# Transformer layers with prompt attention, paged-cache decode, convolution and feed-forward

A Trainium2 kernel in raw Bass, and a series of changes to it. Each change is traced through the code, then its result is given.

The attention part runs over pairs of heads; pair `i` also scores the key pages of sample `i` and sums the value pages of sample `i - 1`. The sync queue loads weights, key pages (four slots of `kpage`) and value pages (two slots of `vpage`). ScalarE makes high parts and exponentials, GpSimd the weights' low parts and most key-page products, TensorE the products and transposes, and VectorE the reductions, maxima and normalising. Each pair has eight score steps, whose `probs` buffers alternate by step parity and are transposed in groups of 1, 2, 3, 4, 1, 2, 3, 4. Semaphores alone order the engines; each `Count` object tracks a wait value, and `counted_loop` carries it across trips.

## The inputs

The reference program's inputs, by name, type and shape:

~~~text
x_prompt: float32 [1, 1024, 1024]
x_sample: float32 [8, 1, 1024]
cache_k: float32 [1, 160, 128, 16, 64]
cache_v: float32 [1, 160, 128, 16, 64]
cache_logf: float32 [1, 160, 128, 16]
state_conv: float32 [1, 8, 2, 1024]
page_table: int32 [8, 16]
norm_mix: float32 [2, 1024]
norm_ffn: float32 [2, 1024]
w_ffn_in: float32 [2, 1024, 5632]
w_ffn_out: float32 [2, 2816, 1024]
norm_final: float32 [1024]
attn_w_qkvf: float32 [1, 1024, 3088]
attn_b_f: float32 [1, 16]
attn_w_o: float32 [1, 1024, 1024]
conv_w_in: float32 [1, 1024, 3072]
conv_kernel: float32 [1, 3, 1024]
conv_w_out: float32 [1, 1024, 1024]
~~~

## The kernel

This version passes the check below. Parts that the changes do not touch are left out, as marked.

~~~python
from contextlib import ExitStack, contextmanager
import concourse.bass as bass
from concourse import mybir
F32 = mybir.dt.float32
F32R = mybir.dt.float32r
BF16 = mybir.dt.bfloat16
I32 = mybir.dt.int32
ALU = mybir.AluOpType
ACT = mybir.ActivationFunctionType
X_AXIS = mybir.AxisListType.X
P = 128
NEG_INF = -1e30
RMS_EPS = 1e-6
class Count:
    def __init__(self, semaphore, step=1):
        self.sem, self.step, self.value, self.ups = semaphore, step, 0, 0
    def up(self):
        self.value = self.value + self.step
        self.ups += 1
        return self.value
@contextmanager
def counted_loop(engine, start, end, per):
    bases = {c: (c.value, c.ups) for c in per}
    with engine.Fori(start, end) as i:
        for c, n in per.items():
            c.value = (i - start) * (n * c.step) + c.value if start else i * (n * c.step) + c.value
        yield i
    for c, n in per.items():
        value, ups = bases[c]
        assert c.ups - ups == n, (c.sem, c.ups - ups, n)
        c.value = value + (end - start) * n * c.step
# ... lines 32 to 37 left out
):
    _, S, D = x_prompt.shape
    NSEQ = x_sample.shape[0]
    _, POOL, PAGE, H, DH = cache_k.shape
    NPG = page_table.shape[1]
    DFF = w_ffn_out.shape[1]
    T = S + NSEQ
    KT = D // P
    TT = S // P
    NB = 3
    TB = T // NB
    BANK = 512
    NPAIR = H // 2
    QS = DH ** -0.5
    NPAGES = NSEQ * NPG
    KSLOT, VSLOT = 4, 2
    HID = DFF // P
    CHUNKS = [6, 6, 5, 5]
# ... lines 56 to 70 left out
    x_spill = nc.dram_tensor("x_spill", [KT, P, T], F32, kind="Internal").ap()
    o_spill = nc.dram_tensor("o_spill", [KT, P, S], F32, kind="Internal").ap()
    q_spill = nc.dram_tensor("q_spill", [NSEQ, D], F32, kind="Internal").ap()
    def w_tile(w, row, kts, col):
        return w[row:row + kts * P, bass.ds(col, P)].rearrange("(k p) c -> p k c", p=P)
    ctx = ExitStack()
    with ctx:
        def sb(name, shape, dt, stack=ctx):
            return stack.enter_context(nc.sbuf_tensor(name, shape, dt))
        def sem(name):
            return ctx.enter_context(nc.semaphore(name))
        PS = ctx.enter_context(nc.psum_tensor("PS", [P, 8 * BANK], F32))
        def group(s):
            return PS[:, 3 * s * BANK:3 * (s + 1) * BANK].rearrange("p (b n) -> p b n", b=NB)[:, :, 0:TB]
        def bank(n, a=0, b=BANK):
            return PS[:, n * BANK + a:n * BANK + b]
        def blocks(ap):
            return ap.rearrange("p (b n) -> p b n", b=NB)
        RS_TAIL = 5 * BANK + 400
# ... lines 90 to 102 left out
        eps = sb("eps", [P, 1], F32)
        att = ExitStack()
        s_bias = sb("s_bias", [P, H, NPAGES], F32, att)
        s_new = sb("s_new", [P, NSEQ, H], F32, att)
        negcum = sb("negcum", [P, S], F32R, att)
        v_s = sb("v_s", [NSEQ, D], F32, att)
        ident_b = sb("ident_b", [P, P], BF16, att)
        mask_b = sb("mask_b", [P, P], BF16, att)
        sel_id = sb("sel_id", [P, H], F32, att)
        zeros = sb("zeros", [P, P], F32, att)
        pages_sb = sb("pages_sb", [1, NPAGES], I32, att)
        with ExitStack() as front:
            xtok = sb("xtok", [P, TT, D], F32, front)
            xsmp = sb("xsmp", [NSEQ, D], F32, front)
            vrow = sb("vrow", [24, D], F32, front)
            xf = [sb(f"xf{s}", [P, T], F32, front) for s in range(2)]
            sqt0 = sb("sqt0", [P, T], F32, front)
            sqs0 = sb("sqs0", [P, T], F32, front)
            hs = sb("hs", [P, KT, NSEQ], F32, front)
# ... lines 122 to 226 left out
        tkt = sem("tkt")
        tke = sem("tke")
        tkl = sem("tkl")
        ktd = sem("ktd")
        vtd = sem("vtd")
        seld = sem("seld")
        sd = sem("sd")
        mxd = sem("mxd")
        exd = sem("exd")
        pnd = sem("pnd")
        ptd = sem("ptd")
        pth = sem("pth")
        ptl = sem("ptl")
        pvd = sem("pvd")
        ocp = sem("ocp")
        oad = sem("oad")
        osp = sem("osp")
        kin = [sem(f"kin{n}") for n in range(KSLOT)]
        vin = [sem(f"vin{n}") for n in range(VSLOT)]
# ... lines 246 to 269 left out
        cvc = sem("cvc")
        yt = sem("yt")
        ytt = sem("ytt")
        yte = sem("yte")
        outs = sem("outs")
        NORMS = dict(mix0=0, mix1=1, ffn0=2, ffn1=3, final=4)
        TAP = 5
        PREV = 8
        steps16 = [(h, t) for h in range(2) for t in range(TT)]
        POOL_K = (1, 2, 4, 5, 6, 7, 8, 9, 10, 11, 12, 13, 14, 15)
        KEYS_IN_PROJECTION = 8
        S_OUT, S_SUM, S_MAX, S_SPREAD = 0, 256, 272, 400
        HQ = H // 4
        def ctr(*sems):
            return [Count(s) for s in sems]
        block = ctx.enter_context(nc.Block())
        @block.sync
        def _(sp):
            sp.dma_start(vrow[0:2, :], norm_mix).then_inc(vrow_in, 16)
# ... lines 289 to 297 left out
            wl = [Count(w_lod[s]) for s in range(2)]
            def load_w(s, src, kts=KT, cols=P, first=False):
                if not first:
                    sp.wait_ge(w_lod[s], wl[s].up())
                sp.dma_start(raw[s][:, 0:kts, 0:cols], src).then_inc(w_raw[s], 16)
            load_w(0, w_qkvf[:, 3 * D:3 * D + H].rearrange("(k p) c -> p k c", p=P), cols=H, first=True)
            load_w(1, w_tile(w_qkvf, 0, KT, D), first=True)
            NSEG = 3 * D // 256
            for n in range(NSEG):
# ... lines 307 to 313 left out
                sp.dma_start(wseg[n % 2][:, :, :],
                             w_qkvf[:, n * 256:(n + 1) * 256].rearrange("(k p) c -> p k c", p=P)).then_inc(wsg[n % 2], 16)
            sp.wait_ge(sme, NSEG)
            sp.dma_start(q_spill, q_s[:, :]).then_inc(qsp, 16)
# ... lines 318 to 325 left out
            sp.wait_ge(out0, 64)
            sp.wait_ge(qsp, 16)
            sp.wait_ge(xsp[0], 16 * KT // 2)
            sp.wait_ge(xsp[1], 16 * KT // 2)
            sp.wait_ge(misc_in, 48)
            kf, vf = ctr(kfr, vfr)
            def page_id(n):
                return sp.value_load(pages_sb[0:1, bass.ds(n, 1)], min_val=0, max_val=POOL - 1)
            def load_k(i, g, fresh):
                if not fresh:
                    sp.wait_ge(kfr, kf.up())
                src = k_pages[bass.ds(page_id(i * NPG + g), 1), :, :].rearrange("a p n -> p (a n)")
                sp.dma_start(kpage[:, g % KSLOT, :], src).then_inc(kin[g % KSLOT], 16)
            def load_v(b, g, fresh):
                if not fresh:
                    sp.wait_ge(vfr, vf.up())
                src = v_pages[bass.ds(page_id(b * NPG + g), 1), :, :].rearrange("a p n -> p (a n)")
                sp.dma_start(vpage[:, g % VSLOT, :], src).then_inc(vin[g % VSLOT], 16)
            def pair(i, first=False, v_fresh=False, last=False):
                if first:
                    sp.dma_start(q_bc[:, :], q_spill[0:1, :].to_broadcast([P, D])).then_inc(qbi, 16)
                load_w(0, w_tile(w_qkvf, 0, KT, i * P + 2 * D))
                if not first:
                    sp.wait_ge(kfr, kf.value + KSLOT)
                    sp.dma_start(q_bc[:, :], q_spill[bass.ds(i, 1), :].to_broadcast([P, D])).then_inc(qbi, 16)
                for g in range(KEYS_IN_PROJECTION):
                    load_k(i, g, first and g < KSLOT)
                    if g == 3 and not first:
                        load_v(i - 1, 0, v_fresh)
                        load_v(i - 1, 1, v_fresh)
                for n in range(16):
                    if n % 2 == 0 and n // 2 < NPG - KEYS_IN_PROJECTION:
                        load_k(i, KEYS_IN_PROJECTION + n // 2, False)
                    if n >= 2 and not first:
                        load_v(i - 1, n, False)
                    if n == 0:
                        load_w(1, w_tile(w_o, 0, KT, P) if last else w_tile(w_qkvf, 0, KT, i * P + (P + D)))
                    if n == 4:
                        load_w(0, w_tile(w_o, 0, KT, 0) if last else w_tile(w_qkvf, 0, KT, i * P + P))
            pair(0, first=True)
            pair(1, v_fresh=True)
            with counted_loop(sp, 2, NPAIR - 1, {wl[0]: 2, wl[1]: 1, kf: 16, vf: 16}) as i:
                pair(i)
            pair(NPAIR - 1, last=True)
            for n in range(NPG):
                load_v(NPAIR - 1, n, False)
            sp.wait_ge(osp, 16 * NPAIR)
            sp.wait_ge(sa9, NSEQ)
            sp.wait_ge(ktd, 16 * NPAIR)
            sp.wait_ge(vtd, 16 * NPAIR)
            for m in range(KT):
                if m >= 2:
# ... lines 378 to 380 left out
            def out_loads(w, row, kts, first_pair=0):
                with counted_loop(sp, first_pair, KT // 2, {wl[0]: 1, wl[1]: 1}) as i:
                    load_w(0, w_tile(w, row, kts, i * (2 * P)), kts)
                    load_w(1, w_tile(w, row, kts, i * (2 * P) + P), kts)
            def ffn_loads(l):
                h0 = 0
                for n in CHUNKS:
                    with counted_loop(sp, 0, n, {wl[0]: 1, wl[1]: 1}) as j:
                        load_w(0, w_tile(w_in[l], 0, KT, j * P + h0 * P))
                        load_w(1, w_tile(w_in[l], 0, KT, j * P + (h0 * P + DFF)))
                    out_loads(w_out[l], h0 * P, n)
                    h0 += n
# ... lines 393 to 407 left out
        def _(gp):
            def own(ins, sem_=po):
                ins.then_inc(sem_, 1)
            steps = Count(po)
            def then(ins):
                ins.then_inc(po, 1)
                gp.wait_ge(po, steps.up())
            gp.memset(eps[:, :], RMS_EPS)
            then(gp.memset(ones[:, :], 1.0))
            gp.affine_select(out=ident[:, :], in_=ones[:, :], compare_op=ALU.is_equal, fill=0.0, base=0,
                             pattern=[[-1, P]], channel_multiplier=1).then_inc(cst, 1)
            then(gp.memset(mask_f[:, :], 0.0))
            gp.affine_select(out=mask_f[:, :], in_=mask_f[:, :], compare_op=ALU.is_ge, fill=NEG_INF, base=0,
                             pattern=[[-1, P]], channel_multiplier=1).then_inc(cst, 1)
            then(gp.affine_select(out=suffix[:, :], in_=ones[:, :], compare_op=ALU.is_ge, fill=0.0, base=0,
                                  pattern=[[-1, P]], channel_multiplier=1))
# ... lines 424 to 427 left out
            gp.affine_select(out=owner[:, :], in_=owner[:, :], compare_op=ALU.is_ge, fill=0.0, base=NPG - 1,
                             pattern=[[-1, P]], channel_multiplier=NPG).then_inc(cst, 1)
            then(gp.memset(sel_id[:, :], 0.0))
            for q in range(4):
                ins = gp.affine_select(out=sel_id[:, :], in_=sel_id[:, :], compare_op=ALU.not_equal, fill=1.0,
                                       base=-32 * q, pattern=[[-1, H]], channel_multiplier=1)
                if q < 3:
                    then(ins)
                else:
                    ins.then_inc(cst, 1)
            gp.memset(s_new[:, :, :], NEG_INF)
            gp.memset(zeros[:, :], 0.0).then_inc(cst, 1)
            gp.memset(negcum[:, :].bitcast(F32), 0.0).then_inc(cst, 1)
            gp.memset(w_hi[0][:, :, :].bitcast(F32), 0.0).then_inc(cst, 1)
            gp.wait_ge(misc_in, 48)
            wh = [Count(w_hid[s]) for s in range(2)]
            sq = Count(sqr)
            def low(s, kts=KT, cols=P):
                gp.wait_ge(w_hid[s], wh[s].up())
                gp.tensor_tensor(w_lo[s][:, 0:kts, 0:cols], raw[s][:, 0:kts, 0:cols],
                                 w_hi[s][:, 0:kts, 0:cols].bitcast(F32), ALU.subtract).then_inc(w_lod[s], 1)
            sums = Count(sqa)
            def add_squares(total, tile, first=False):
                gp.wait_ge(sqr, sq.up())
                if not first:
                    gp.wait_ge(sqa, sums.value)
                gp.tensor_tensor(total, total, tile, ALU.add).then_inc(sqa, 1)
                sums.up()
# ... lines 456 to 461 left out
                    low(1)
            gp.wait_ge(ftr, KT)
            gp.wait_ge(vec_t, 1)
            gp.indirect_dma_start(out=lf[:, :], out_offset=None, in_=logf_pages,
                                  in_offset=bass.IndirectOffsetOnAxis(ap=page_col[:, 0:1], axis=0)).then_inc(lf_in, 16)
            low(0)
            gp.wait_ge(ready, 1)
            kp = [Count(kin[n], 16) for n in range(KSLOT)]
            qb = Count(qbi, 16)
            def multiply(g):
                kp[g % KSLOT].up()
                if g in POOL_K:
                    gp.wait_ge(kin[g % KSLOT], kp[g % KSLOT].value)
                    gp.tensor_tensor(kpage[:, g % KSLOT, :], kpage[:, g % KSLOT, :], q_bc[:, :], ALU.mult)\
                      .then_inc(kml, 1)
            def pair(first):
                gp.wait_ge(qbi, qb.up())
                for g in range(4):
                    multiply(g)
                low(0)
                for g in range(4, KEYS_IN_PROJECTION):
                    multiply(g)
                for n in range(8):
                    multiply(KEYS_IN_PROJECTION + n)
                    if n == 1:
                        low(1)
                    if n == 5:
                        low(0)
            pair(True)
            with counted_loop(gp, 1, NPAIR, {qb: 1, wh[0]: 2, wh[1]: 1,
                                             **{kp[n]: 4 for n in range(KSLOT)}}) as i:
                pair(False)
            z3 = t2[:, 0:T]
            rsc = Count(rs)
            def out_lows(last=False, final=False):
                def turn(more=True):
                    for s in range(2):
                        if more:
                            low(s)
                        if final:
                            add_squares(z3, t3[:, :])
# ... lines 503 to 512 left out
            hi_c = Count(bhi)
            def ffn_lows(last):
                for c, n in enumerate(CHUNKS):
                    with counted_loop(gp, 0, n, {wh[0]: 1, wh[1]: 1, hi_c: 1}) as j:
# ... lines 517 to 519 left out
                        gp.tensor_tensor(b_lo[:, bass.ds(j, 1), :].rearrange("p a t -> p (a t)"), t1[:, :],
                                         b_hi[:, bass.ds(j, 1), :].rearrange("p a t -> p (a t)").bitcast(F32),
                                         ALU.subtract).then_inc(blo, 1)
                    end = c == len(CHUNKS) - 1
                    out_lows(last=last and end, final=end)
            hi_c.value = KT
            gp.wait_ge(oad, 8 * NPAIR)
            gp.wait_ge(sa9, NSEQ)
            out_lows(final=True)
# ... lines 529 to 537 left out
        def _(act):
# ... lines 539 to 542 left out
            def then(ins):
                ins.then_inc(ac, 1)
                act.wait_ge(ac, steps.up())
            def high(s, cols=P, fresh=False):
                act.wait_ge(w_raw[s], wr[s].up())
                if not fresh:
                    act.wait_ge(mm[s], done[s].up())
                act.activation(w_hi[s][:, :, 0:cols], raw[s][:, :, 0:cols], ACT.Copy).then_inc(w_hid[s], 1)
            act.wait_ge(x_in, 32)
            act.wait_ge(cst, 7)
            then(act.activation(sqt0[0:NSEQ, 0:D], xsmp[:, :], ACT.Square, accum_out=small[0:NSEQ, 0:1]))
            act.activation(small[0:NSEQ, 1:2], small[0:NSEQ, 0:1], ACT.Sqrt, bias=eps[0:NSEQ, :],
                           scale=1.0 / D).then_inc(rsm, 1)
            sa, fe, rd = ctr(sqa, fev, rs)
            def normed(m, x, norm, square_to):
                act.activation(a_hi[:, m, :] if isinstance(m, int) else
                               a_hi[:, bass.ds(m, 1), :].rearrange("p a t -> p (a t)"),
                               x, ACT.Copy, scale=vecs[:, m, NORMS[norm]:NORMS[norm] + 1] if isinstance(m, int) else
                               vecs[:, bass.ds(m, 1), NORMS[norm]:NORMS[norm] + 1].rearrange("p a o -> p (a o)"))\
                   .then_inc(ahi, 1)
                squares(x, square_to)
            def squares_free():
                act.wait_ge(sqa, sa.value)
            def squares(x, square_to):
                act.activation(square_to, x, ACT.Square).then_inc(sqr, 1)
                sa.up()
            def roots():
                act.wait_ge(rs, rd.up())
                act.activation(rinv[:, S:T], PS[:, RS_TAIL:RS_TAIL + NSEQ], ACT.Sqrt, bias=eps[:, :],
                               scale=1.0 / D).then_inc(rq, 1)
                act.activation(rinv[:, 0:S], PS[:, 6 * BANK:8 * BANK], ACT.Sqrt, bias=eps[:, :],
                               scale=1.0 / D).then_inc(rq, 1)
# ... lines 575 to 583 left out
            roots()
            high(0)
            act.wait_ge(fz, 1)
            then(act.activation(ge[:, :], gz[:, :], ACT.Abs))
            act.activation(ge[:, :], ge[:, :], ACT.Exp, scale=-1.0).then_inc(fa, 1)
            act.wait_ge(fz, 2)
            act.activation(gd[:, :], gw[:, :], ACT.Ln).then_inc(fa, 1)
            act.wait_ge(ready, 1)
            evc[0].up()
            tk, sdc, ptc, mx, pn, pv, s5, oac, kd, vd = ctr(tkt, sd, ptd, mxd, pnd, pvd, sa5, oad, ktd, vtd)
            kd.step = vd.step = 16
            ow = Count(osp, 16)
            plc = Count(ptl)
            def pair(i, first=False, sample=True):
                high(0)
                act.wait_ge(ev[0], evc[0].up())
                act.activation(q_hi[:, :], qv_raw[:, 0:S], ACT.Copy).then_inc(qkv_h, 1)
                act.wait_ge(ev[1], evc[1].up())
                act.activation(k_hi[:, :], k_raw[:, 0:S], ACT.Copy).then_inc(qkv_h, 1)
                evc[0].up()
                if sample:
                    act.wait_ge(sa5, s5.up())
                    act.activation(ps[:, :, :], z[:, :, :], ACT.Exp).then_inc(sa6, 1)
                if not first:
                    act.wait_ge(ktd, kd.up())
                for n in range(2):
                    act.wait_ge(tkt, tk.up())
                    act.activation(k_tok[:, 4 * n:4 * n + 4, :], bank(4 + n).rearrange("p (t c) -> p t c", c=P),
                                   ACT.Copy).then_inc(tke, 1)
                    then_count()
                act.wait_ge(tke, tkv.value)
                act.dma_start(k_out[:, :, bass.ds(i * P, P)], k_tok[:, :, :]).then_inc(ktd, 16)
                slot = [0]
                def exponentials(n, t):
                    h, jj = n // 4, n % 4
                    t += 2 * jj
                    k = 8 * h + t
                    w = P * (t + 1)
                    act.wait_ge(mxd, mx.up())
                    act.activation(probs[(n % 2) * 2 + t % 2][:, 0:w],
                                   PS[:, 2 * (t % 2) * BANK:2 * (t % 2) * BANK + w], ACT.Exp,
                                   bias=nmax[:, k:k + 1], accum_out=lsum[:, k:k + 1]).then_inc(exd, 1)
                def v_rows():
                    if not first:
                        act.wait_ge(vtd, vd.up())
                    for n in range(2):
                        act.wait_ge(tkt, tk.up())
                        act.activation(v_tok[:, 4 * n:4 * n + 4, :], bank(4 + n).rearrange("p (t c) -> p t c", c=P), ACT.Copy)
                        for h in range(2):
# ... lines 633 to 637 left out
                    act.wait_ge(tke, tkv.value)
                    act.dma_start(v_out[:, :, bass.ds(i * P, P)], v_tok[:, :, :]).then_inc(vtd, 16)
                def high_transposed(g, n):
                    act.wait_ge(ptd, ptc.up())
                    if not (first and n <= 2 and g == 0):
                        act.wait_ge(pvd, pv.up())
                    act.activation(pt_hi[slot[0] % 2][:, :], bank(4 + slot[0] % 2), ACT.Copy).then_inc(pth, 1)
                    slot[0] += 1
                def output_half(n):
                    h, jj = n // 4, n % 4
                    for _ in range(jj + 1):
                        opd.up()
                    act.wait_ge(pvd, opd.value)
                    if not (first and n == 0):
                        act.wait_ge(oad, oac.up())
                    rows = (P - DH, P) if h == 0 else (0, DH)
                    act.activation(o_tmp[h * DH:(h + 1) * DH, :], PS[rows[0]:rows[1], 6 * BANK:6 * BANK + 256],
                                   ACT.Copy).then_inc(ocp, 1)
                for n in range(10):
                    if n == 1:
                        v_rows()
                    if n < 8:
                        exponentials(n, 0)
                    if n >= 2:
                        output_half(n - 2)
                    groups = (n - 1) % 4 + 1 if 0 < n < 9 else 0
                    for g in range(min(3, groups)):
                        high_transposed(g, n)
                    if n < 8:
                        exponentials(n, 1)
                    if groups == 4:
                        high_transposed(3, n)
                    if n == 1:
                        high(1)
                    if n == 5:
                        high(0)
                act.wait_ge(oad, oac.value + 1)
                act.dma_start(o_spill[bass.ds(i, 1), :, :].rearrange("a p t -> p (a t)"), o_pair[:, :]).then_inc(osp, 16)
            tkv = Count(tke)
            def then_count():
                tkv.up()
            opd = Count(pvd)
            pair(0, first=True, sample=False)
            with counted_loop(act, 1, NPAIR, {wr[0]: 2, wr[1]: 1, done[0]: 2, done[1]: 1, evc[0]: 2, evc[1]: 1, tk: 4, tkv: 4,
                                              mx: 16, ptc: 20, pv: 20, oac: 8, kd: 1, vd: 1, s5: 1,
                                              opd: 20}) as i:
                pair(i)
            act.wait_ge(sa5, s5.up())
            act.activation(ps[:, :, :], z[:, :, :], ACT.Exp).then_inc(sa6, 1)
            oc = Count(oas)
            for m in range(KT):
                act.wait_ge(oas, oc.up())
                act.activation(b_hi[:, m, :], (t0, t1)[m % 2][:, :], ACT.Copy).then_inc(bhi, 1)
            def tile(t, m):
                return t[:, bass.ds(m, 1), :].rearrange("p a t -> p (a t)")
            def out_highs(norm, last=False):
                def turn(i, more=True):
                    for s in range(2):
# ... lines 696 to 761 left out
        def _(pe):
            wlo = [Count(w_lod[s]) for s in range(2)]
            evd = [Count(ev[s]) for s in range(2)]
            def product(s, hi, lo, kts=KT, fresh=False, parts=None):
                open_product(s, fresh)
                product_steps(s, hi, lo, range(kts), kts, parts)
            def open_product(s, fresh=False):
                pe.wait_ge(w_lod[s], wlo[s].up())
                if not fresh:
                    pe.wait_ge(ev[s], evd[s].up())
# ... lines 772 to 799 left out
            def sum_squares(total):
                for _ in range(KT):
                    sq.up()
                pe.wait_ge(sqa, sq.value)
                pe.matmul(bank(6), ones[:, :], total[:, 0:BANK], start=True, stop=True)
                pe.matmul(bank(7), ones[:, :], total[:, BANK:S], start=True, stop=True)
                pe.matmul(PS[:, RS_TAIL:RS_TAIL + NSEQ], ones[:, :], total[:, S:T], start=True, stop=True)\
                  .then_inc(rs, 1)
# ... lines 808 to 811 left out
            def normed_ready():
                for _ in range(KT):
                    lo_parts.up()
                pe.wait_ge(alo, lo_parts.value)
# ... lines 816 to 835 left out
            pe.matmul(bank(7, 0, H), suffix[:, :], tot[:, :], start=True, stop=False)
            pe.matmul(bank(7, 0, H), owner[:, :], lt[0:NSEQ, TT * H:(TT + 1) * H], start=False, stop=True).then_inc(lco, 1)
            pe.wait_ge(lcb, 1)
            for h in range(H):
# ... lines 840 to 850 left out
            def sample_max():
                pe.wait_ge(sa1, s1.up())
                pe.transpose(PS[0:H, 7 * BANK + S_MAX:7 * BANK + S_MAX + P], zmax[:, :], ident[:, :]).then_inc(sa2, 1)
            def sample_spread():
                pe.wait_ge(sa3, s3.up())
                pe.matmul(bank(7, S_SPREAD, S_SPREAD + H), ones[0:H, :], mdiag[:, :], start=True, stop=True)\
                  .then_inc(sa4, 1)
            def quadrant(j, a, b):
                return PS[32 * j:32 * j + HQ, 7 * BANK + a:7 * BANK + b]
            def sample_sum():
                pe.wait_ge(sa7, s7.up())
                for j in range(4):
                    ins = pe.matmul(quadrant(j, S_SUM, S_SUM + 1), psum_s[:, HQ * j:HQ * (j + 1)], ones[:, 0:1],
                                    start=True, stop=True)
                ins.then_inc(sa8, 1)
            def value_page(g):
                pe.wait_ge(vin[g % VSLOT], vi[g % VSLOT].up())
                for j in range(4):
                    ins = pe.matmul(quadrant(j, S_OUT, S_OUT + 256), ps[:, g, HQ * j:HQ * (j + 1)],
                                    vpage[:, g % VSLOT, 256 * j:256 * (j + 1)], start=g == 0, stop=False)
                ins.then_inc(vfr, 1)
            def value_new():
                for j in range(4):
                    pe.matmul(quadrant(j, S_OUT, S_OUT + 256), ps[0:NSEQ, NPG, HQ * j:HQ * (j + 1)],
                              v_s[:, 256 * j:256 * (j + 1)], start=False, stop=True)
            def sample_turn():
                pe.wait_ge(so1, so.up())
                for c in range(2):
                    ins = pe.transpose(bank(7, S_OUT + c * P, S_OUT + (c + 1) * P), o_rows[:, c * P:(c + 1) * P],
                                       ident[:, :])
                ins.then_inc(so2, 1)
            def rows(h):
                return slice(h * DH, (h + 1) * DH)
            def scores(h, t):
# ... lines 885 to 889 left out
                for a, b in spans:
# ... lines 891 to 894 left out
                    pe.matmul(out, q_hi[r, q], k_lo[r, a:b], start=False, stop=False)
                    ins = pe.matmul(out, sel[h][r, :], negcum[r, a:b], start=False, stop=not diagonal)
                    if diagonal:
                        ins = pe.matmul(PS[:, base + t * P:base + (t + 1) * P], ident_b[:, :], mask_b[:, :],
                                        start=False, stop=True)
                ins.then_inc(sd, 1)
            def transpose_group(n, g, slot):
                for k in range(2):
                    for t in range(2):
                        future = g == n % 4 and k > t
                        src = zeros[:, :] if future else probs[(n % 2) * 2 + t][:, (2 * g + k) * P:(2 * g + k + 1) * P]
                        ins = pe.transpose(bank(4 + slot % 2, (2 * k + t) * P, (2 * k + t + 1) * P), src, ident[:, :])
                ins.then_inc(ptd, 1)
            def value_group(h, jj, g, slot, new=False):
                pe.wait_ge(ptl, pl.up())
                if g == 0 and not new:
                    pe.wait_ge(oad, oa.up())
                for k in range(2):
                    kt = 2 * g + k
                    v = v_pack[:, kt, h, :, :].rearrange("p a d -> p (a d)")
                    pe.matmul(PS[:, 6 * BANK:6 * BANK + 256], v, pt_hi[slot % 2][:, 256 * k:256 * (k + 1)],
                              start=kt == 0, stop=False)
                    ins = pe.matmul(PS[:, 6 * BANK:6 * BANK + 256], v, pt_lo[slot % 2][:, 256 * k:256 * (k + 1)],
                                    start=False, stop=kt == 2 * jj + 1)
                ins.then_inc(pvd, 1)
            def transposes(src, n):
                for t in range(4):
                    ins = pe.transpose(bank(4 + n, t * P, (t + 1) * P), src[:, (4 * n + t) * P:(4 * n + t + 1) * P],
                                       ident[:, :])
                ins.then_inc(tkt, 1)
            def pair(first=False, sample=True, last=False):
                if not first:
                    pe.wait_ge(exd, ex.value)
# ... lines 928 to 950 left out
                for n in range(9):
                    def score(t, n=n):
                        if n > 0:
                            pe.wait_ge(exd, ex.up())
                        scores(n // 4, 2 * (n % 4) + t)
# ... lines 956 to 968 left out
                    if n > 0:
# ... lines 970 to 973 left out
                        pn.up()
                        pe.wait_ge(pnd, pn.up())
                        for g in range(min(2, jj + 1)):
                            transpose_group(n - 1, g, slot + g)
# ... lines 978 to 1014 left out
            def out_product(kts):
                product(0, b_hi, b_lo, kts, parts=bl)
                product(1, b_hi, b_lo, kts)
                with counted_loop(pe, 1, KT // 2, {wlo[0]: 1, wlo[1]: 1, evd[0]: 1, evd[1]: 1}) as i:
                    product(0, b_hi, b_lo, kts)
                    product(1, b_hi, b_lo, kts)
            def next_norm():
                pe.wait_ge(ev[1], evd[1].value + 1)
                sum_squares(t2)
# ... lines 1024 to 1026 left out
            def first_normed():
                product(0, a_hi, a_lo, parts=lo_parts)
                next_norm()
                pe.wait_ge(rq, rqc.up())
                rqc.up()
# ... lines 1032 to 1069 left out
        def _(dve):
            steps = Count(dv)
            def then(ins):
                ins.then_inc(dv, 1)
                dve.wait_ge(dv, steps.up())
# ... lines 1075 to 1086 left out
            def reciprocals():
                rqc.up()
                dve.wait_ge(rq, rqc.up())
                dve.reciprocal(rinv[:, :], rinv[:, :]).then_inc(rr, 1)
                dve.wait_ge(rr, rrc.up())
            def read_out(s, out, scale=1.0):
                dve.wait_ge(mm[s], done[s].up())
                return dve.scalar_tensor_tensor(out=blocks(out), in0=group(s), scalar=scale, in1=blocks(rinv[:, :]),
                                                op0=ALU.mult, op1=ALU.mult)
# ... lines 1096 to 1197 left out
            plc, pnc, mxc = ctr(ptl, pnd, mxd)
            def key_page(g, first):
                slot = kpage[:, g % KSLOT, :]
                dve.wait_ge(kin[g % KSLOT], kp[g % KSLOT].up())
                if g == 0:
                    dve.wait_ge(qbi, qb.up())
                if g in POOL_K:
                    dve.wait_ge(kml, km.up())
                else:
                    then(dve.tensor_tensor(slot, slot, q_bc[:, :], ALU.mult))
                dve.tensor_reduce(s_raw[:, g, :], slot.rearrange("p (h d) -> p h d", d=DH), X_AXIS, ALU.add)\
                   .then_inc(kfr, 1)
                kf.up()
            def sample_scores(b):
                dve.wait_ge(kfr, kf.value)
                bias = s_bias[:, :, bass.ds(b * NPG, NPG)].rearrange("p h g -> p g h")
                dve.tensor_tensor(z[:, 0:NPG, :], s_raw[:, :, :], bias, ALU.add)
                new = s_new[:, bass.ds(b, 1), :]
                then(dve.tensor_copy(z[:, NPG:NPG + 1, :], new))
                dve.tensor_reduce(zmax[:, :], z[:, :, :].rearrange("p g h -> p h g"), X_AXIS, ALU.max).then_inc(sa1, 1)
            def sample_maxima():
                dve.wait_ge(sa2, s2.up())
                then(dve.tensor_reduce(mcol[:, :], PS[0:H, 7 * BANK + S_MAX:7 * BANK + S_MAX + P], X_AXIS, ALU.max))
                dve.tensor_scalar(mdiag[:, :], ident[0:H, 0:H], mcol[:, 0:1], None, ALU.mult).then_inc(sa3, 1)
            def sample_shift():
                dve.wait_ge(sa4, s4.up())
                dve.tensor_tensor(z[:, :, :], z[:, :, :], bank(7, S_SPREAD, S_SPREAD + H).unsqueeze(1).to_broadcast([P, NPG + 1, H]),
                                  ALU.subtract).then_inc(sa5, 1)
            def sample_sums():
                dve.wait_ge(sa6, s6.up())
                dve.tensor_reduce(psum_s[:, :], ps[:, :, :].rearrange("p g h -> p h g"), X_AXIS, ALU.add).then_inc(sa7, 1)
            def sample_scale():
                dve.wait_ge(sa8, s8.up())
                then(dve.reciprocal(rl[:, :], bank(7, S_SUM, S_SUM + 1)))
                dve.tensor_scalar(o_rows[:, :], bank(7, S_OUT, S_OUT + 256), rl[:, 0:1], None, ALU.mult).then_inc(so1, 1)
            def sample_output(b):
                dve.wait_ge(so2, s9.up())
# ... lines 1235 to 1241 left out
            def pair(i, first=False, sample=True):
                if sample:
                    sample_scores(i - 1)
                dve.wait_ge(qkv_l, qlc.value) if not first else None
                read_out(0, qv_raw[:, :], QS).then_inc(ev[0], 1)
                evc[0].up()
                dve.wait_ge(ev[0], evc[0].value)
                dve.wait_ge(qkv_h, qh.up())
                dve.tensor_tensor(q_lo[:, :], qv_raw[:, 0:S], q_hi[:, :].bitcast(F32), ALU.subtract).then_inc(qkv_l, 1)
                qlc.up()
                for h in range(2):
# ... lines 1253 to 1256 left out
                    key_page(g, first)
                if sample:
                    sample_maxima()
                read_out(1, k_raw[:, :]).then_inc(ev[1], 1)
                evc[1].up()
                dve.wait_ge(ev[1], evc[1].value)
                dve.wait_ge(qkv_h, qh.up())
                dve.tensor_tensor(k_lo[:, :], k_raw[:, 0:S], k_hi[:, :].bitcast(F32), ALU.subtract).then_inc(qkv_l, 1)
                qlc.up()
                for g in (4, 5):
                    key_page(g, first)
                if sample:
                    sample_shift()
                key_page(6, first)
                dve.wait_ge(qkv_l, qlc.value)
                read_out(0, qv_raw[:, :]).then_inc(ev[0], 1)
                evc[0].up()
                key_page(7, first)
                slot = [0]
                def low_v():
                    te.up()
                    te.up()
                    for n in range(2):
                        dve.wait_ge(tke, te.up())
                        for h in range(2):
                            ins = dve.tensor_tensor(
                                v_pack[:, 4 * n:4 * n + 4, h, 1, :],
                                bank(4 + n).rearrange("p (t h c) -> p t h c", h=2, c=DH)[:, :, h, :],
                                v_pack[:, 4 * n:4 * n + 4, h, 0, :].bitcast(F32), ALU.subtract)
                        ins.then_inc(tkl, 1)
                def maxima(n, t):
                    h, jj = n // 4, n % 4
                    t += 2 * jj
                    dve.wait_ge(sd, sdc.up())
                    base = 2 * (t % 2) * BANK
                    dve.tensor_reduce(nmax[:, 8 * h + t:8 * h + t + 1], PS[:, base:base + P * (t + 1)], X_AXIS,
                                      ALU.max, negate=True).then_inc(mxd, 1)
                def low_transposed(g, n):
                    dve.wait_ge(pth, pt.up())
                    if not (first and n <= 2 and g == 0):
                        dve.wait_ge(pvd, pvc.up())
                    dve.tensor_tensor(pt_lo[slot[0] % 2][:, :], bank(4 + slot[0] % 2),
                                      pt_hi[slot[0] % 2][:, :].bitcast(F32), ALU.subtract).then_inc(ptl, 1)
                    slot[0] += 1
                def output_sum(n):
# ... lines 1302 to 1306 left out
                    dve.tensor_tensor(o_pair[r, 256 * jj:256 * (jj + 1)], PS[r, 6 * BANK:6 * BANK + 256],
                                      o_tmp[r, :], ALU.add).then_inc(oad, 1)
                def normalised(n, t):
                    h, jj = n // 4, n % 4
                    t += 2 * jj
                    k = 8 * h + t
                    dve.wait_ge(exd, ex.up())
                    then(dve.reciprocal(lsum[:, k:k + 1], lsum[:, k:k + 1]))
                    pr = probs[(n % 2) * 2 + t % 2][:, 0:P * (t + 1)]
                    dve.tensor_scalar(pr, pr, lsum[:, k:k + 1], None, ALU.mult).then_inc(pnd, 1)
                for n in range(10):
                    if n == 1:
                        low_v()
                    if n < 8:
                        maxima(n, 0)
                    if n >= 2:
                        output_sum(n - 2)
                    groups = (n - 1) % 4 + 1 if 0 < n < 9 else 0
                    for g in range(min(2, groups)):
                        low_transposed(g, n)
                    if n < 8:
                        normalised(n, 0)
                        maxima(n, 1)
                        if groups < 3:
                            key_page(KEYS_IN_PROJECTION + n, first)
                    elif n == 8 and sample:
                        sample_scale()
                    if n == 0 and sample:
                        sample_sums()
                    if groups > 2:
                        low_transposed(2, n)
                    if n < 8:
                        normalised(n, 1)
                        if groups > 2:
                            key_page(KEYS_IN_PROJECTION + n, first)
                    if groups > 3:
                        low_transposed(3, n)
                if sample:
                    sample_output(i - 1)
            def sel_col(i, h):
                return sel_id[:, bass.ds(2 * i + h, 1)]
            qlc = Count(qkv_l)
            evc = [Count(ev[s]) for s in range(2)]
            evc[0].value = 1
# ... lines 1351 to 1364 left out
            for m in range(KT):
# ... lines 1366 to 1371 left out
                dve.wait_ge(bhi, bh.up())
                dve.tensor_tensor(b_lo[:, m, :], t[:, :], b_hi[:, m, :].bitcast(F32), ALU.subtract).then_inc(blo, 1)
            dve.wait_ge(blo, KT)
            dve.wait_ge(xin, 16)
            bl = Count(blo)
            bl.value = KT
            def tile(t, m):
                return t[:, bass.ds(m, 1), :].rearrange("p a t -> p (a t)")
# ... lines 1380 to 1417 left out
                    def vec(a, b=None, f=f):
                        return vecs[:, bass.ds(f, 1), a:b or a + 1].rearrange("p a o -> p (a o)")
# ... lines 1420 to 1450 left out
_INS = ["x_prompt", "x_sample", "cache_k", "cache_v", "cache_logf", "state_conv", "page_table",
        "norm_mix", "norm_ffn", "w_ffn_in", "w_ffn_out", "norm_final",
        "attn_w_qkvf", "attn_b_f", "attn_w_o", "conv_w_in", "conv_kernel", "conv_w_out"]
def kernel(**inputs):
# ... lines 1455 to 1459 left out
    for name in _INS:
        a = _np.ascontiguousarray(inputs[name])
        arrays[f"in_{name}"] = a
        args.append(nc.dram_tensor(f"in_{name}", a.shape, mybir.dt.from_np(a.dtype), kind="ExternalInput").ap())
# ... lines 1464 to 1469 left out
    for i, shape in enumerate(outs):
        args.append(nc.dram_tensor(f"out_{i}", shape, F32, kind="ExternalOutput").ap())
# ... lines 1472 to 1475 left out
~~~

## The check

Each version is built for the chip and then run in the instruction-level simulator with its race detector on. The run must end, and the outputs must be finite and agree with the reference within bounds. A version can fail by a data race (a PSUM bank conflict among them), a semaphore race, a deadlock, NaN or inf, wrong values, a read of memory that it has not written, or a refusal by the build. The simulator fills memory that was never written with NaN and refuses most reads of bytes that still belong to an earlier tile.

## Change 1, to the kernel above

~~~diff
--- before.py
+++ after.py
@@ -332,14 +332,14 @@
             def page_id(n):
                 return sp.value_load(pages_sb[0:1, bass.ds(n, 1)], min_val=0, max_val=POOL - 1)
             def load_k(i, g, fresh):
+                src = k_pages[bass.ds(page_id(i * NPG + g), 1), :, :].rearrange("a p n -> p (a n)")
                 if not fresh:
                     sp.wait_ge(kfr, kf.up())
-                src = k_pages[bass.ds(page_id(i * NPG + g), 1), :, :].rearrange("a p n -> p (a n)")
                 sp.dma_start(kpage[:, g % KSLOT, :], src).then_inc(kin[g % KSLOT], 16)
             def load_v(b, g, fresh):
+                src = v_pages[bass.ds(page_id(b * NPG + g), 1), :, :].rearrange("a p n -> p (a n)")
                 if not fresh:
                     sp.wait_ge(vfr, vf.up())
-                src = v_pages[bass.ds(page_id(b * NPG + g), 1), :, :].rearrange("a p n -> p (a n)")
                 sp.dma_start(vpage[:, g % VSLOT, :], src).then_inc(vin[g % VSLOT], 16)
             def pair(i, first=False, v_fresh=False, last=False):
                 if first:
@@ -359,9 +359,9 @@
                     if n >= 2 and not first:
                         load_v(i - 1, n, False)
                     if n == 0:
-                        load_w(1, w_tile(w_o, 0, KT, P) if last else w_tile(w_qkvf, 0, KT, i * P + (P + D)))
+                        load_w(1, w_tile(w_o, 0, KT, P) if last else w_tile(w_qkvf, 0, KT, (i + 1) * P + D))
                     if n == 4:
-                        load_w(0, w_tile(w_o, 0, KT, 0) if last else w_tile(w_qkvf, 0, KT, i * P + P))
+                        load_w(0, w_tile(w_o, 0, KT, 0) if last else w_tile(w_qkvf, 0, KT, (i + 1) * P))
             pair(0, first=True)
             pair(1, v_fresh=True)
             with counted_loop(sp, 2, NPAIR - 1, {wl[0]: 2, wl[1]: 1, kf: 16, vf: 16}) as i:
~~~

The change evaluates `page_id` ahead of the `kfr` and `vfr` waits in `load_k` and `load_v`, and rewrites two weight column offsets in terms of `(i + 1) * P`. Two things are to be checked: whether the page index loaded from `pages_sb` is still the one each `dma_start` uses after its wait, and whether the rewritten `load_w` offsets select the same columns for every `i`.

`page_id` is a `sp.value_load` at index `i * NPG + g` or `b * NPG + g`, so the index follows from the loop position alone. Each call makes one load and uses it in the one `sp.dma_start` that ends the call; only a `wait_ge` now stands between them, and the next `value_load` belongs to the next call. `kfr` rises with the DVE's reduce of a `kpage` slot and `vfr` with the last matmul of `value_page`, so both waits concern data slots. `sp.wait_ge(misc_in, 48)` still stands ahead of every call. The DMA stays behind its slot wait: in pair 0, page 4 needs `kfr` at 1, the reduce of page 0. The `up()` calls keep their order, 16 per trip for `kf` and for `vf`. Each transfer takes the right page into a free slot.

With P at 128, `i * P + (P + D)` and `(i + 1) * P + D` are both 128 + D for `i` = 0 and 384 + D for `i` = 2. Likewise `i * P + P` equals `(i + 1) * P`. The last pair takes the `w_o` arms, which are unchanged. The columns are the same for every `i`.

Verdict: it passes the check.

Result: the version passed the check.

## Change 2, on top of change 1

This one passes the check and is taken as given; a later change starts from it.

~~~diff
--- before.py
+++ after.py
@@ -276,7 +276,7 @@
         TAP = 5
         PREV = 8
         steps16 = [(h, t) for h in range(2) for t in range(TT)]
-        POOL_K = (1, 2, 4, 5, 6, 7, 8, 9, 10, 11, 12, 13, 14, 15)
+        POOL_K = (1, 2, 4, 5, 7, 8, 9, 10, 11, 12, 13, 14, 15)
         KEYS_IN_PROJECTION = 8
         S_OUT, S_SUM, S_MAX, S_SPREAD = 0, 256, 272, 400
         HQ = H // 4
@@ -332,14 +332,14 @@
             def page_id(n):
                 return sp.value_load(pages_sb[0:1, bass.ds(n, 1)], min_val=0, max_val=POOL - 1)
             def load_k(i, g, fresh):
-                src = k_pages[bass.ds(page_id(i * NPG + g), 1), :, :].rearrange("a p n -> p (a n)")
                 if not fresh:
                     sp.wait_ge(kfr, kf.up())
+                src = k_pages[bass.ds(page_id(i * NPG + g), 1), :, :].rearrange("a p n -> p (a n)")
                 sp.dma_start(kpage[:, g % KSLOT, :], src).then_inc(kin[g % KSLOT], 16)
             def load_v(b, g, fresh):
-                src = v_pages[bass.ds(page_id(b * NPG + g), 1), :, :].rearrange("a p n -> p (a n)")
                 if not fresh:
                     sp.wait_ge(vfr, vf.up())
+                src = v_pages[bass.ds(page_id(b * NPG + g), 1), :, :].rearrange("a p n -> p (a n)")
                 sp.dma_start(vpage[:, g % VSLOT, :], src).then_inc(vin[g % VSLOT], 16)
             def pair(i, first=False, v_fresh=False, last=False):
                 if first:
@@ -350,14 +350,11 @@
                     sp.dma_start(q_bc[:, :], q_spill[bass.ds(i, 1), :].to_broadcast([P, D])).then_inc(qbi, 16)
                 for g in range(KEYS_IN_PROJECTION):
                     load_k(i, g, first and g < KSLOT)
-                    if g == 3 and not first:
-                        load_v(i - 1, 0, v_fresh)
-                        load_v(i - 1, 1, v_fresh)
                 for n in range(16):
                     if n % 2 == 0 and n // 2 < NPG - KEYS_IN_PROJECTION:
                         load_k(i, KEYS_IN_PROJECTION + n // 2, False)
-                    if n >= 2 and not first:
-                        load_v(i - 1, n, False)
+                    if not first:
+                        load_v(i - 1, n, v_fresh and n < VSLOT)
                     if n == 0:
                         load_w(1, w_tile(w_o, 0, KT, P) if last else w_tile(w_qkvf, 0, KT, (i + 1) * P + D))
                     if n == 4:
@@ -594,6 +591,7 @@
             kd.step = vd.step = 16
             ow = Count(osp, 16)
             plc = Count(ptl)
+            gran = [1, 2, 3, 4] * 2
             def pair(i, first=False, sample=True):
                 high(0)
                 act.wait_ge(ev[0], evc[0].up())
@@ -661,12 +659,12 @@
                     if n >= 2:
                         output_half(n - 2)
                     groups = (n - 1) % 4 + 1 if 0 < n < 9 else 0
-                    for g in range(min(3, groups)):
+                    for g in range(min(2, groups)):
                         high_transposed(g, n)
                     if n < 8:
                         exponentials(n, 1)
-                    if groups == 4:
-                        high_transposed(3, n)
+                    for g in range(2, groups):
+                        high_transposed(g, n)
                     if n == 1:
                         high(1)
                     if n == 5:
@@ -1263,15 +1261,13 @@
                 dve.wait_ge(qkv_h, qh.up())
                 dve.tensor_tensor(k_lo[:, :], k_raw[:, 0:S], k_hi[:, :].bitcast(F32), ALU.subtract).then_inc(qkv_l, 1)
                 qlc.up()
-                for g in (4, 5):
+                for g in range(4, 8):
                     key_page(g, first)
                 if sample:
                     sample_shift()
-                key_page(6, first)
                 dve.wait_ge(qkv_l, qlc.value)
                 read_out(0, qv_raw[:, :]).then_inc(ev[0], 1)
                 evc[0].up()
-                key_page(7, first)
                 slot = [0]
                 def low_v():
                     te.up()
@@ -1327,8 +1323,7 @@
                     if n < 8:
                         normalised(n, 0)
                         maxima(n, 1)
-                        if groups < 3:
-                            key_page(KEYS_IN_PROJECTION + n, first)
+                        key_page(KEYS_IN_PROJECTION + n, first)
                     elif n == 8 and sample:
                         sample_scale()
                     if n == 0 and sample:
@@ -1337,8 +1332,6 @@
                         low_transposed(2, n)
                     if n < 8:
                         normalised(n, 1)
-                        if groups > 2:
-                            key_page(KEYS_IN_PROJECTION + n, first)
                     if groups > 3:
                         low_transposed(3, n)
                 if sample:
~~~

## Change 3, on top of change 2

~~~diff
--- before.py
+++ after.py
@@ -109,7 +109,6 @@
         ident_b = sb("ident_b", [P, P], BF16, att)
         mask_b = sb("mask_b", [P, P], BF16, att)
         sel_id = sb("sel_id", [P, H], F32, att)
-        zeros = sb("zeros", [P, P], F32, att)
         pages_sb = sb("pages_sb", [1, NPAGES], I32, att)
         with ExitStack() as front:
             xtok = sb("xtok", [P, TT, D], F32, front)
@@ -233,6 +232,7 @@
         sd = sem("sd")
         mxd = sem("mxd")
         exd = sem("exd")
+        pzd = sem("pzd")
         pnd = sem("pnd")
         ptd = sem("ptd")
         pth = sem("pth")
@@ -355,10 +355,9 @@
                         load_k(i, KEYS_IN_PROJECTION + n // 2, False)
                     if not first:
                         load_v(i - 1, n, v_fresh and n < VSLOT)
-                    if n == 0:
+                    if n == 2:
+                        load_w(0, w_tile(w_o, 0, KT, 0) if last else w_tile(w_qkvf, 0, KT, (i + 1) * P))
                         load_w(1, w_tile(w_o, 0, KT, P) if last else w_tile(w_qkvf, 0, KT, (i + 1) * P + D))
-                    if n == 4:
-                        load_w(0, w_tile(w_o, 0, KT, 0) if last else w_tile(w_qkvf, 0, KT, (i + 1) * P))
             pair(0, first=True)
             pair(1, v_fresh=True)
             with counted_loop(sp, 2, NPAIR - 1, {wl[0]: 2, wl[1]: 1, kf: 16, vf: 16}) as i:
@@ -432,8 +431,7 @@
                     then(ins)
                 else:
                     ins.then_inc(cst, 1)
-            gp.memset(s_new[:, :, :], NEG_INF)
-            gp.memset(zeros[:, :], 0.0).then_inc(cst, 1)
+            gp.memset(s_new[:, :, :], NEG_INF).then_inc(cst, 1)
             gp.memset(negcum[:, :].bitcast(F32), 0.0).then_inc(cst, 1)
             gp.memset(w_hi[0][:, :, :].bitcast(F32), 0.0).then_inc(cst, 1)
             gp.wait_ge(misc_in, 48)
@@ -465,12 +463,19 @@
             gp.wait_ge(ready, 1)
             kp = [Count(kin[n], 16) for n in range(KSLOT)]
             qb = Count(qbi, 16)
+            npd = Count(ptd)
             def multiply(g):
                 kp[g % KSLOT].up()
                 if g in POOL_K:
                     gp.wait_ge(kin[g % KSLOT], kp[g % KSLOT].value)
                     gp.tensor_tensor(kpage[:, g % KSLOT, :], kpage[:, g % KSLOT, :], q_bc[:, :], ALU.mult)\
                       .then_inc(kml, 1)
+            def zero_block(h, t):
+                if t % 2 == 0:
+                    c = 128 * (t + 1)
+                    gp.tensor_tensor(probs[(4 * h + t // 2) % 2 * 2][:, c:c + P], ones[:, :], ones[:, :],
+                                     ALU.subtract).then_inc(pzd, 1)
+            gran = [2 * 0 + 1, 2, 3, 4] * 2
             def pair(first):
                 gp.wait_ge(qbi, qb.up())
                 for g in range(4):
@@ -479,13 +484,23 @@
                 for g in range(4, KEYS_IN_PROJECTION):
                     multiply(g)
                 for n in range(8):
+                    h, jj = n // 4, n % 4
+                    if n >= 2:
+                        for _ in range(gran[n - 2]):
+                            npd.up()
+                        gp.wait_ge(ptd, npd.value)
+                    elif not first:
+                        for _ in range(gran[6 + n]):
+                            npd.up()
+                        gp.wait_ge(ptd, npd.value)
+                    zero_block(h, 2 * jj)
                     multiply(KEYS_IN_PROJECTION + n)
-                    if n == 1:
+                    if n == 2:
                         low(1)
-                    if n == 5:
+                    if n == 3:
                         low(0)
             pair(True)
-            with counted_loop(gp, 1, NPAIR, {qb: 1, wh[0]: 2, wh[1]: 1,
+            with counted_loop(gp, 1, NPAIR, {qb: 1, wh[0]: 2, wh[1]: 1, npd: 20,
                                              **{kp[n]: 4 for n in range(KSLOT)}}) as i:
                 pair(False)
             z3 = t2[:, 0:T]
@@ -587,7 +602,7 @@
             act.activation(gd[:, :], gw[:, :], ACT.Ln).then_inc(fa, 1)
             act.wait_ge(ready, 1)
             evc[0].up()
-            tk, sdc, ptc, mx, pn, pv, s5, oac, kd, vd = ctr(tkt, sd, ptd, mxd, pnd, pvd, sa5, oad, ktd, vtd)
+            tk, sdc, ptc, mx, pn, pv, s5, oac, kd, vd, zf = ctr(tkt, sd, ptd, mxd, pnd, pvd, sa5, oad, ktd, vtd, pzd)
             kd.step = vd.step = 16
             ow = Count(osp, 16)
             plc = Count(ptl)
@@ -618,6 +633,8 @@
                     k = 8 * h + t
                     w = P * (t + 1)
                     act.wait_ge(mxd, mx.up())
+                    if t % 2 == 0:
+                        act.wait_ge(pzd, zf.up())
                     act.activation(probs[(n % 2) * 2 + t % 2][:, 0:w],
                                    PS[:, 2 * (t % 2) * BANK:2 * (t % 2) * BANK + w], ACT.Exp,
                                    bias=nmax[:, k:k + 1], accum_out=lsum[:, k:k + 1]).then_inc(exd, 1)
@@ -663,12 +680,12 @@
                         high_transposed(g, n)
                     if n < 8:
                         exponentials(n, 1)
+                    if n == 2:
+                        high(1)
+                    if n == 3:
+                        high(0)
                     for g in range(2, groups):
                         high_transposed(g, n)
-                    if n == 1:
-                        high(1)
-                    if n == 5:
-                        high(0)
                 act.wait_ge(oad, oac.value + 1)
                 act.dma_start(o_spill[bass.ds(i, 1), :, :].rearrange("a p t -> p (a t)"), o_pair[:, :]).then_inc(osp, 16)
             tkv = Count(tke)
@@ -677,7 +694,7 @@
             opd = Count(pvd)
             pair(0, first=True, sample=False)
             with counted_loop(act, 1, NPAIR, {wr[0]: 2, wr[1]: 1, done[0]: 2, done[1]: 1, evc[0]: 2, evc[1]: 1, tk: 4, tkv: 4,
-                                              mx: 16, ptc: 20, pv: 20, oac: 8, kd: 1, vd: 1, s5: 1,
+                                              mx: 16, ptc: 20, pv: 20, oac: 8, kd: 1, vd: 1, s5: 1, zf: 8,
                                               opd: 20}) as i:
                 pair(i)
             act.wait_ge(sa5, s5.up())
@@ -899,9 +916,8 @@
             def transpose_group(n, g, slot):
                 for k in range(2):
                     for t in range(2):
-                        future = g == n % 4 and k > t
-                        src = zeros[:, :] if future else probs[(n % 2) * 2 + t][:, (2 * g + k) * P:(2 * g + k + 1) * P]
-                        ins = pe.transpose(bank(4 + slot % 2, (2 * k + t) * P, (2 * k + t + 1) * P), src, ident[:, :])
+                        ins = pe.transpose(bank(4 + slot % 2, (2 * k + t) * P, (2 * k + t + 1) * P),
+                                           probs[(n % 2) * 2 + t][:, (2 * g + k) * P:(2 * g + k + 1) * P], ident[:, :])
                 ins.then_inc(ptd, 1)
             def value_group(h, jj, g, slot, new=False):
                 pe.wait_ge(ptl, pl.up())
~~~

The change replaces `zeros` with blocks that Pool's `zero_block` writes into `probs`, and moves the next pair's weight loads, highs and lows to other steps. Two things are to be checked: whether `ptd` and `pzd` order each zero block between the old and new `transpose_group` reads, and whether the waits of `load_w`, `high`, `low` and `zero_block` form no cycle.

In step n, `zero_block` writes columns P(2jj+1) to P(2jj+2) of `probs[(n % 2) * 2]`, the block with k = 1, t = 0; `exponentials(n, 0)` stops at its left edge. Step n-2 read that buffer. `ptd` rises per group, 20 a pair. Pool waits for 1 before step 2 and 13 before step 7; the next pair's steps 0 and 1 need 16 and 20, matching `npd: 20`. Matmuls finish in order (the Trainium skill, "TensorE: Matmul & The Clock Gate"), so old reads are over. New reads follow through `pzd`, `exd`, `normalised` and `pnd`, with eight `pzd` counts on both sides.

On sp, step 2's `load_w` calls wait for the `low(0)` after `multiply(3)` and an earlier `low(1)`. ACT's `high(1)` needs sp there, but the following `exponentials(3, 0)` already needed `key_page(10)`, loaded in sp's step 4. Pool's `low(1)` follows `high(1)` and precedes block 3; block 3 precedes `exponentials(3, 0)`, `high(0)`, `low(0)` and block 4 in turn. Each of block n's `ptd` groups precedes its own `low_transposed` call in the DVE's step n-1 (for blocks 0 and 1, steps 7 and 8 of the pair before); `maxima(n, 0)`, which `exponentials(n, 0)` already needed, follows those calls and `key_page(7 + n)`. Every wait points backward, so no cycle forms.

Verdict: it passes the check.

Result: the version passed the check.

## Change 4, on top of change 1

~~~diff
--- before.py
+++ after.py
@@ -332,14 +332,14 @@
             def page_id(n):
                 return sp.value_load(pages_sb[0:1, bass.ds(n, 1)], min_val=0, max_val=POOL - 1)
             def load_k(i, g, fresh):
-                src = k_pages[bass.ds(page_id(i * NPG + g), 1), :, :].rearrange("a p n -> p (a n)")
                 if not fresh:
                     sp.wait_ge(kfr, kf.up())
+                src = k_pages[bass.ds(page_id(i * NPG + g), 1), :, :].rearrange("a p n -> p (a n)")
                 sp.dma_start(kpage[:, g % KSLOT, :], src).then_inc(kin[g % KSLOT], 16)
             def load_v(b, g, fresh):
-                src = v_pages[bass.ds(page_id(b * NPG + g), 1), :, :].rearrange("a p n -> p (a n)")
                 if not fresh:
                     sp.wait_ge(vfr, vf.up())
+                src = v_pages[bass.ds(page_id(b * NPG + g), 1), :, :].rearrange("a p n -> p (a n)")
                 sp.dma_start(vpage[:, g % VSLOT, :], src).then_inc(vin[g % VSLOT], 16)
             def pair(i, first=False, v_fresh=False, last=False):
                 if first:
@@ -350,18 +350,14 @@
                     sp.dma_start(q_bc[:, :], q_spill[bass.ds(i, 1), :].to_broadcast([P, D])).then_inc(qbi, 16)
                 for g in range(KEYS_IN_PROJECTION):
                     load_k(i, g, first and g < KSLOT)
-                    if g == 3 and not first:
-                        load_v(i - 1, 0, v_fresh)
-                        load_v(i - 1, 1, v_fresh)
                 for n in range(16):
                     if n % 2 == 0 and n // 2 < NPG - KEYS_IN_PROJECTION:
                         load_k(i, KEYS_IN_PROJECTION + n // 2, False)
-                    if n >= 2 and not first:
-                        load_v(i - 1, n, False)
-                    if n == 0:
+                    if not first:
+                        load_v(i - 1, n, v_fresh and n < VSLOT)
+                    if n == 2:
+                        load_w(0, w_tile(w_o, 0, KT, 0) if last else w_tile(w_qkvf, 0, KT, (i + 1) * P))
                         load_w(1, w_tile(w_o, 0, KT, P) if last else w_tile(w_qkvf, 0, KT, (i + 1) * P + D))
-                    if n == 4:
-                        load_w(0, w_tile(w_o, 0, KT, 0) if last else w_tile(w_qkvf, 0, KT, (i + 1) * P))
             pair(0, first=True)
             pair(1, v_fresh=True)
             with counted_loop(sp, 2, NPAIR - 1, {wl[0]: 2, wl[1]: 1, kf: 16, vf: 16}) as i:
@@ -435,8 +431,7 @@
                     then(ins)
                 else:
                     ins.then_inc(cst, 1)
-            gp.memset(s_new[:, :, :], NEG_INF)
-            gp.memset(zeros[:, :], 0.0).then_inc(cst, 1)
+            gp.memset(s_new[:, :, :], NEG_INF).then_inc(cst, 1)
             gp.memset(negcum[:, :].bitcast(F32), 0.0).then_inc(cst, 1)
             gp.memset(w_hi[0][:, :, :].bitcast(F32), 0.0).then_inc(cst, 1)
             gp.wait_ge(misc_in, 48)
~~~

The change issues value pages inside the 16-step loop, moves both next-pair `load_w` calls to step 2, and drops the `zeros` memset, with its `cst` increment now on the `s_new` memset. Two things are to be checked: whether `sp` reaches those `load_w` calls without needing work queued behind `high(1)` or `low(1)`, and whether `zeros` holds 0.0 wherever `transpose_group` reads it.

In pair 0, `if not first` keeps every `load_v` away, so sp's step 2 stands behind `load_k` for pages up to 9. Pages 8 and 9 wait for `kfr` at 5 and 6, reduces that the DVE makes in `for g in (4, 5)`, ahead of its steps. `load_w(0, ...)` waits for the `low(0)` after `multiply(3)`, and `load_w(1, ...)` for the `low(1)` ahead of `pair(True)`. None is queued behind the pair's own `high(1)` or `low(1)`, so pair 0 gets past this place.

`zeros` stays allocated as 128 by 128, but the memset that filled it is removed; only its `cst` increment survives, on `s_new`. In PE step 1, `transpose_group` runs for n = 0, g = 0. With k = 1 and t = 0, `future` is true and `src` is `zeros[:, :]`, which the simulator holds as NaN. It is transposed into columns 256 to 383 of the PSUM bank `bank(4 + slot % 2, ...)`, which become NaN on all 128 partitions. A chip would take whatever bytes `zeros` holds as weights of later keys. The fault is met in pair 0, before any value page is loaded.

Verdict: it produces NaN or inf.

Result: the version produced NaN or inf.

~~~text
NonfiniteError: PS has 16384 nan elements, 25%
~~~
